# Two-layer trunk: retention, state-space, differential and cross attention, squared-ReLU MLP

A Trainium2 kernel in Tile, and a series of changes to it. Each change is traced through the code, then its result is given.

Activations are kept transposed in `hT` as pairs of a rounded part and a remainder, and `fetch` loads each weight piece into `raw` and splits it into `hi` and `lo`; TensorE sums the products of these parts into PSUM accumulators. `wpiece` hands out pieces in the order of `plan`, with `AHEAD` pieces prefetched and `NHL` slots for the split pairs. Background work (parameter tables, the loads of `self.x`, state-space setup) is written as generators in `self.bg`, and `self.tick` runs their next steps between projection pieces. For layer 0 the generator `self.first` builds `hT0` quarter by quarter inside `proj_pair`. Dependencies are tracked in the order in which the code writes the instructions, so a reader waits only for writers that stand before it.

## The inputs

The reference program's inputs, by name, type and shape:

~~~text
x: float32 [1, 256, 2048]
mem: float32 [1, 256, 2048]
positions: int32 [1, 256]
rel_bias: float32 [32, 8]
w_in: float32 [2, 2048, 5632]
w_out: float32 [2, 2048, 2048]
lam_re: float32 [2, 32, 64]
lam_im: float32 [2, 32, 64]
log_dt: float32 [2, 32]
b_re: float32 [2, 32, 64, 16]
b_im: float32 [2, 32, 64, 16]
c_re: float32 [2, 32, 16, 64]
c_im: float32 [2, 32, 16, 64]
d_skip: float32 [2, 512]
w_glu: float32 [2, 512, 512]
lam_q1: float32 [2, 64]
lam_k1: float32 [2, 64]
lam_q2: float32 [2, 64]
lam_k2: float32 [2, 64]
g_subln: float32 [2, 128]
w_xq: float32 [2, 2048, 512]
w_xkv: float32 [2, 2048, 1024]
w_xo: float32 [2, 512, 2048]
w_up: float32 [2, 2048, 8192]
w_down: float32 [2, 8192, 2048]
g_mix_pre: float32 [2, 2048]
g_mix_post: float32 [2, 2048]
g_mem: float32 [2, 2048]
g_x_pre: float32 [2, 2048]
g_x_post: float32 [2, 2048]
g_mlp_pre: float32 [2, 2048]
g_mlp_post: float32 [2, 2048]
~~~

## The kernel

This version passes the check below. Parts that the changes do not touch are left out, as marked.

~~~python
import math
from contextlib import ExitStack
import concourse.bass as bass
import concourse.tile as tile
from concourse import mybir
from concourse._compat import with_exitstack
F32 = mybir.dt.float32
F32R = mybir.dt.float32r
I32 = mybir.dt.int32
BF16 = mybir.dt.bfloat16
AF = mybir.ActivationFunctionType
ALU = mybir.AluOpType
AX = mybir.AxisListType
PSUM = bass.MemoryType.PSUM
DRAM = bass.MemoryType.DRAM
P = 128
D = 2048
S = 256
NK = D // P
L = 2
FF = 8192
EPS = 1e-6
DH = 8
DKW = 384
C_RQ, C_RK, C_RV, C_RG, C_DV = 0, 1, 2, 3, 4
G_SU, G_DQ, G_DK = 0, 2, 6
# ... lines 27 to 40 left out
class Trunk:
# ... lines 42 to 51 left out
    def nm(self, s):
        self.uid += 1
        return f"{s}_{self.uid}"
    def pool(self, name, bufs=1, space=None, ctx=None, **kw):
        if space is not None:
            kw["space"] = space
        return (ctx or self.ctx).enter_context(self.tc.tile_pool(name=name, bufs=bufs, **kw))
    def sm(self, tag="sm"):
        return self.ps_sm.tile([P, 512], F32, tag="sm", name=self.nm("sm"))
    def tick(self, n=1):
        for _ in range(n):
            while self.bg:
                try:
                    next(self.bg[0])
                    break
                except StopIteration:
                    self.bg.pop(0)
            else:
                return
    def pause(self, n):
        for _ in range(n):
            yield
    def lanes(self, *gens):
        gens = list(gens)
        while gens:
            for g in list(gens):
                if next(g, 0) is not None:
                    gens.remove(g)
                else:
                    yield
    def drain(self, upto=None):
        while self.bg and (upto is None or upto in self.bg):
            self.tick()
    def consts(self):
        nc, i = self.nc, self.i
        cp = self.cp
        pk = cp.tile([P, PK_N], F32, name="pk")
        nc.sync.dma_start(out=pk[:, 0:PK["gT"][1]], in_=i["pk"][:, 0:PK["gT"][1]])
        self.ident, self.gT, self.dsk = (pk[:, PK[n][0]:PK[n][1]] for n in ("ident", "gT", "dsk"))
        self.misc, self.gs = pk[:, PK["misc"][0]:PK["misc"][1]], pk[:, PK["gs"][0]:PK["gs"][1]].rearrange("p (l e) -> p l e", l=L)
        self.mhalf = cp.tile([P, 4], F32, name="mhalf")
        nc.gpsimd.memset(self.mhalf, -0.5)
        self.rest = (pk[:, PK["gT"][1]:PK_N], i["pk"][:, PK["gT"][1]:PK_N])
    def warm_up(self):
        nc = self.nc
        z = self.tmp.tile([P, 512], BF16, tag="junk", name="warm", bufs=1)
        nc.vector.memset(z, 0.0)
        ps = self.sm()
        for _ in range(self.WARM):
            nc.tensor.matmul(ps, lhsT=z[:, 0:P], rhs=z, start=True, stop=True)
        t = self.tmp.tile([P, 4], F32, tag="tiny", name=self.nm("warm"), bufs=8)
        nc.scalar.copy(out=t, in_=self.mhalf)
    def rstd(self, out, ss, scale, n):
        nc = self.nc
        m = self.tmp.tile([P, 4], F32, tag="tiny", name=self.nm("ms"), bufs=8)
        nc.vector.tensor_scalar(m[:, 0:n], ss, scale, EPS, ALU.mult, ALU.add)
        nc.gpsimd.tensor_tensor(out=out, in0=m[:, 0:n], in1=self.mhalf[:, 0:n], op=ALU.pow)
    def square_sum(self, src, accum, n=512):
        j = self.tmp.tile([P, 512], BF16, tag="junk", name=self.nm("junk"), bufs=1)
        self.nc.scalar.activation(j[:, 0:n], src, AF.Square, accum_out=accum)
    def split_act(self, hi, lo, src):
        self.nc.scalar.copy(out=hi, in_=src)
        self.nc.vector.tensor_tensor(out=lo, in0=src, in1=hi.bitcast(F32), op=ALU.subtract)
    def plan(self):
        for l in range(L):
            def chunk(n, c, kps, *pre):
                return [(n, (l, *pre, c, k)) for k in kps]
            for c, k in self.PAIR[l]:
                yield "w_ina", (l, (C_RV, C_RG)[c], k)
            for c in (C_RQ, C_RK):
                yield from chunk("w_ina", c, range(8))
            for half in range(2):
                groups = [] if half else [G_SU, G_SU + 1]
                for g in groups + [G_DQ + 2 * half, G_DQ + 2 * half + 1, G_DK + 2 * half, G_DK + 2 * half + 1]:
                    yield from chunk("w_inb", g, range(4))
# ... lines 127 to 143 left out
    def fetch(self):
        key = next(self.todo, None)
        if key is None:
            return
        src = self.i[key[0]]
        for k in key[1]:
            src = src[k]
        a, b = src.shape[1:]
        raw = self.wp.tile([P, a, b], F32, tag="raw", name=self.nm("raw"), bufs=self.NRAW)
        parts = [raw]
        if self.fresh:
            self.fresh = False
            parts = [raw[:, n:n + 1] for n in range(a)]
            for n in range(a):
                self.nc.scalar.dma_start(out=parts[n], in_=src[:, n:n + 1])
        else:
            self.nc.sync.dma_start(out=raw, in_=src)
        hi = self.wp.tile([P, a, b], F32R, tag="hi", name=self.nm("hi"), bufs=self.NHL)
        lo = self.wp.tile([P, a, b], F32R, tag="lo", name=self.nm("lo"), bufs=self.NHL)
        with self.tc.high_priority(offset=50 if self.rush else 0):
            for n, r in enumerate(parts):
                h, w = (hi, lo) if len(parts) == 1 else (hi[:, n:n + 1], lo[:, n:n + 1])
                self.nc.scalar.copy(out=h, in_=r)
                self.nc.vector.tensor_tensor(out=w, in0=r, in1=h.bitcast(F32), op=ALU.subtract)
        self.have.append((key, hi, lo))
    def wpiece(self, name, *idx):
        while len(self.have) <= self.ahead:
            n = len(self.have)
            self.fetch()
            if len(self.have) == n:
                break
        key, hi, lo = self.have.pop(0)
        assert key == (name, idx), (key, name, idx)
        return hi, lo
    def T8(self, slot, shape, dt=F32R, name="t"):
        return self.tp.tile(shape, dt, tag=f"T{slot}", name=self.nm(name), bufs=1)
    def newT(self, name, first):
        return [self.T8(first + q, [P, 4, 2, S], F32R, name) for q in range(4)]
    def scale_split(self, hT, j, ts_, src, gcol, qs=range(4)):
        for q in qs:
            g = self.gT[:, gcol + 4 * j + q:gcol + 4 * j + q + 1]
            hi = hT[j][:, q, 0, ts_]
            self.nc.scalar.activation(hi, src[:, q, :], AF.Copy, scale=g)
            self.nc.vector.scalar_tensor_tensor(out=hT[j][:, q, 1, ts_], in0=src[:, q, :], scalar=g, in1=hi.bitcast(F32), op0=ALU.mult, op1=ALU.subtract)
    def from_T(self, hT, srcT, gcol, room=None):
        for j in range(4):
            raw = room[j // 2][:, j % 2] if room else self.wp.tile([P, 4, S], F32, tag="raw", name=self.nm("rawT"), bufs=self.NRAW)
            cuts = ((0, 1), (1, 2), (2, 4)) if room and j == 0 else ((0, 4),)
            for c0, c1 in cuts:
                self.nc.sync.dma_start(out=raw[:, c0:c1], in_=srcT[:, 4 * j + c0:4 * j + c1, :])
                with self.tc.high_priority(offset=1000 if room else 0):
                    self.scale_split(hT, j, slice(0, S), raw, gcol, range(c0, c1))
                if j == 0 and c1 < 4 and room:
                    yield
            yield
    def build_T(self, hT, src, t, j, gcol):
        nc = self.nc
        ps = self.sm()
        for q in range(4):
            nc.tensor.transpose(ps[:, q * P:(q + 1) * P], src[:, q * P:(q + 1) * P], self.ident)
        ts_ = slice(t * P, (t + 1) * P)
        self.scale_split(hT, j, ts_, ps.rearrange("p (a b) -> p a b", a=4), gcol)
    def after(self, dst, src):
        self.nc.gpsimd.tensor_copy(dst, (src[:, 0, 0, 0:1] if len(src.shape) == 4 else src[:, 0, 0:1]).bitcast(F32))
    def load_x(self, t):
        for c in range(2):
            cs = slice(c * D // 2, (c + 1) * D // 2)
            self.after(self.x[:, t, cs.start:cs.start + 1], self.hT0[2 + t])
            self.nc.gpsimd.dma_start(out=self.x[:, t, cs], in_=self.i["x"][0, t * P:(t + 1) * P, cs])
    def begin(self):
        par = self.params()
        self.r_x = []
        for n in range(15):
            next(par, None)
            if n in (9, 12):
                self.load_x((n - 9) // 3)
            if n > 12:
                self.r_x.append(self.x_stat(n - 13))
            yield
        yield from par
    def x_stat(self, t):
        ss = self.tmp.tile([P, 4], F32, tag="tiny", name=self.nm("ss"), bufs=8)
        for j in range(4):
            self.square_sum(self.x[:, t, j * 512:(j + 1) * 512], ss[:, j:j + 1])
        return self.total_rstd(ss)
    def total_rstd(self, ss):
        tot = self.tmp.tile([P, 4], F32, tag="tiny", name=self.nm("tot"), bufs=8)
        self.nc.vector.tensor_reduce(out=tot[:, 0:1], in_=ss, axis=AX.X, op=ALU.add)
        r = self.tmp.tile([P, 1], F32, tag="rs", name=self.nm("rs"), bufs=8)
        self.rstd(r, tot[:, 0:1], 1.0 / D, 1)
        return r
    def mm_A(self, a, lhs, kp, w, t, first, last):
        hi, lo = w
        for kk in range(2):
            h = lhs(2 * kp + kk)
            xh, xl = h[:, 0, t * P:(t + 1) * P], h[:, 1, t * P:(t + 1) * P]
            self.nc.tensor.matmul(a, lhsT=xh, rhs=hi[:, kk, :], start=first and kk == 0, stop=False)
            self.nc.tensor.matmul(a, lhsT=xh, rhs=lo[:, kk, :], start=False, stop=False)
            self.nc.tensor.matmul(a, lhsT=xl, rhs=hi[:, kk, :], start=False, stop=last and kk == 1)
    def acc2(self):
        return self.ps_acc.tile([P, 2, 512], F32, tag="acc", name=self.nm("acc"))
    def proj_A(self, lhs, nk, wap, c, sink, arg=None, kps=None, lag=(0, 0)):
        acc = self.acc2()
        kps = kps or list(range(nk // 2))
        n = len(kps)
        ws = {}
        def do(t, p):
            if self.first is not None and p % 2 == 0 and next(self.first, 0) is not None:
                self.first = None
            if p not in ws:
                ws[p] = self.wpiece(*wap, c, kps[p])
            self.mm_A(acc[:, t, :], lhs, kps[p], ws[p], t, p == 0, p == n - 1)
        l0, l1 = lag
        order = []
        p1 = 0
        for p in range(n):
            order.append((0, p))
            behind = l0 if p < n // 2 else l1
            while p1 <= p - behind:
                order.append((1, p1))
                p1 += 1
        for t, p in order:
# ... lines 266 to 272 left out
        if l1:
            sink(acc, arg, 1, 2)
        else:
            sink(acc, arg, 0, 2)
    def proj_pair(self, lhs, wap, cs, sinks, args, pair, lag):
        accs = {}
        ws = {}
        def do(t, n):
            c, k = pair[n]
            if c not in accs:
                accs[c] = self.acc2()
            if t == 0:
                if self.first is not None and c == 0 and k % 2 == 0:
                    for _ in range(1 if k else 3):
                        if self.first is not None and next(self.first, 0) is not None:
                            self.first = None
                ws[n] = self.wpiece(*wap, cs[c], k)
            self.mm_A(accs[c][:, t, :], lhs, k, ws[n], t, k == 0, k == 7)
            if t == 1:
                del ws[n]
                if k == 7:
                    sinks[c](accs[c], args[c], 0, 2)
        done = 0
        for n in range(len(pair)):
            do(0, n)
            while done <= n - (lag if n < 4 else 0):
                do(1, done)
                done += 1
            self.tick(self.nt)
    def proj_B(self, rhs, nk, wap, c, sink, arg=None, split=False, halves=False):
        nc = self.nc
        acc = self.acc2()
        ws = []
        for kp in range(nk // 4):
            w = self.wpiece(*wap, c, kp)
            if split:
                self.mm_Bt(acc, rhs, kp, w, 0, kp == 0, kp == nk // 4 - 1)
                ws.append(w)
            else:
                hi, lo = w
                if halves:
                    for t in range(2):
                        self.mm_Bh(acc[:, t, :], rhs, kp, hi, lo, slice(t * P, (t + 1) * P), kp == 0, kp == nk // 4 - 1)
                    self.tick(self.nt)
                    continue
                for kk in range(4):
                    k = 4 * kp + kk
                    h = rhs(k)
                    for t in range(2):
                        a, cs = acc[:, t, 0:S], slice(t * P, (t + 1) * P)
                        nc.tensor.matmul(a, lhsT=hi[:, kk, cs], rhs=h[:, 0, :], start=(k == 0), stop=False)
                        nc.tensor.matmul(a, lhsT=hi[:, kk, cs], rhs=h[:, 1, :], start=False, stop=False)
                        nc.tensor.matmul(a, lhsT=lo[:, kk, cs], rhs=h[:, 0, :], start=False, stop=(k == nk - 1))
            self.tick(self.nt)
        for kp, w in enumerate(ws):
            self.mm_Bt(acc, rhs, kp, w, 1, kp == 0, kp == nk // 4 - 1)
        if split or halves:
            lo = self.tmp.tile([P, 2, S], F32, tag="f512", name=self.nm("ul"), bufs=2)
            nc.scalar.copy(out=lo, in_=acc[:, :, S:2 * S])
            s = self.tmp.tile([P, 2, S], F32, tag="b512", name=self.nm("us"), bufs=2)
            nc.vector.tensor_tensor(out=s, in0=acc[:, :, 0:S], in1=lo, op=ALU.add)
            sink(s, arg)
        else:
            sink(acc[:, :, 0:S], arg)
    def mm_Bh(self, a, rhs, kp, hi, lo, cs, first, last):
        nc = self.nc
        turned = cs.start > 0 and not first
# ... lines 340 to 346 left out
    def mm_Bt(self, acc, rhs, kp, w, tt, first, last):
        nc = self.nc
        hi, lo = w
        for kk in range(4):
            h = rhs(4 * kp + kk)[:, :, tt * P:(tt + 1) * P]
            for t in range(2):
                a = acc[:, t, 0:512].rearrange("p (u x) -> p u x", u=2)[:, :, tt * P:(tt + 1) * P]
                nc.tensor.matmul(a, lhsT=hi[:, kk, t * P:(t + 1) * P], rhs=h, start=first and kk == 0, stop=False)
                nc.tensor.matmul(a, lhsT=lo[:, kk, t * P:(t + 1) * P], rhs=h, start=False, stop=last and kk == 3)
# ... lines 356 to 394 left out
    def params(self):
# ... lines 396 to 400 left out
            def tile(_, shape, dt, name=None):
                n = 1
                for s_ in shape[1:]:
                    n *= s_
                a = sc[:, used[0]:used[0] + n]
                used[0] += n
                if dt != F32:
                    a = a.bitcast(dt)
                if len(shape) > 2:
                    names = "abcd"[:len(shape) - 1]
                    a = a.rearrange(f"p ({' '.join(names)}) -> p {' '.join(names)}", **{names[k]: shape[k + 1] for k in range(len(names))})
                return a
        wp = Scratch()
        if True:
            pt = wp.tile([P, PT_N], F32)
# ... lines 416 to 422 left out
            dt_ = cp.tile([P, 2, 32], F32, name="tabd")
# ... lines 424 to 429 left out
            w32 = lambda dt=F32, n=32: wp.tile([P, n], dt, name=self.nm("w"))
            kv = self.tp.tile([P, 2048], F32, tag="KV", name="trigw", bufs=1)
            NA = 416
# ... lines 433 to 443 left out
            tb, tc2 = (self.tmp.tile([P, 512], F32, tag="b512", name=n, bufs=2) for n in ("angb", "angc"))
            ang = tb[:, 0:NA]
            posf = wp.tile([P, 2], F32, name="posf")
# ... lines 447 to 455 left out
            self.trig = cp.tile([P, 2, 320], F32, name="trig")
# ... lines 457 to 462 left out
            self.pw = cp.tile([P, 3, 5, 32], F32, name="pw")
# ... lines 464 to 466 left out
            self.m4 = cp.tile([P, 32], F32, name="m4")
# ... lines 468 to 483 left out
            self.fz = cp.tile([P, 2, 32], F32, name="fz")
# ... lines 485 to 492 left out
            self.lam = cp.tile([P, L], F32, name="lam")
            lv = part("lam").rearrange("p (a x) -> p a x", a=4)
            pr4 = self.tmp.tile([P, 2, L, 64], F32, tag="b512", name="lamp", bufs=2)
            for k in range(2):
                v.tensor_tensor(out=pr4[:, k].rearrange("p l d -> p (l d)"), in0=lv[:, 2 * k, :], in1=lv[:, 2 * k + 1, :], op=ALU.mult)
            sd = wp.tile([P, 2, L], F32, name="lams")
            v.tensor_reduce(out=sd, in_=pr4, axis=AX.X, op=ALU.add)
            ed = wp.tile([P, 2, L], F32, name="lame")
# ... lines 501 to 507 left out
    def s5_bufs(self, l):
        if l == 0:
            return [self.T8(4, [P, 2048], F32, "ws"), self.T8(5, [P, 2048], F32, "ws"), self.ws2]
        return [self.s5w.tile([P, 2048], F32, name=self.nm("ws")), self.s5w.tile([P, 2048], F32, name=self.nm("ws")), self.s5w.tile([P, 1664], F32, name=self.nm("ws"))]
    def s5_setup(self, l, gate=None):
# ... lines 513 to 566 left out
        BJ = take(0, 0, na, 2, 4, 2, 16)
# ... lines 568 to 583 left out
        def pcol(U):
            return slice(l * 16 + na * U, l * 16 + na * U + na)
# ... lines 586 to 604 left out
        def rows_of(u):
            return slice(2 * (u % nb), 2 * (u % nb) + 2)
        def stage_b(u):
            ps = pss[u] = self.sm()
            bj = BJ[:, rows_of(u)]
            for a in range(2):
                for r in range(2):
                    k = 2 * a + r
                    nc.tensor.transpose(ps[:, k * P:(k + 1) * P], bj[:, a, r].rearrange("p j g h -> p (j g h)"), self.ident)
                    nc.scalar.copy(out=B3[k].rearrange("p (j x) -> p j x", j=4), in_=bj[:, a, r, 3].rearrange("p g h -> p (g h)").unsqueeze(1).to_broadcast([P, 4, 32]))
        def stage_c(u):
            nc.scalar.copy(out=wtm[u % 2][:, 0:512], in_=pss[u])
            ps = pss[u] = self.sm()
            c5 = C5[:, rows_of(u)]
            for a in range(2):
                for r in range(2):
                    nc.tensor.matmul(ps[:, a * P:(a + 1) * P], lhsT=B3[2 * a + r], rhs=c5[:, a, r, 0:4, :].rearrange("p m h -> p (m h)"), start=(r == 0), stop=(r == 1))
# ... lines 622 to 650 left out
    def su_sink(self, acc, arg):
        dst, f = arg
        for a in range(2):
            self.nc.vector.tensor_tensor(out=dst[:, f + a].rearrange("p j c -> p c j"), in0=acc[:, a, :].rearrange("p (c j) -> p c j", j=4),
                                         in1=self.row.rearrange("p (c j) -> p c j", j=4), op=ALU.mult)
    def s5_relayout(self, suP):
        nc = self.nc
        U4 = self.s5p.tile([P, 16, 64], F32, tag="s4", name=self.nm("U4"), bufs=3)
        d = self.dp.tile([P, 4, 4, 64], F32, name=self.nm("dU"))
        nc.gpsimd.dma_start(out=d, in_=suP)
        dv = d.rearrange("(q r) f j c -> j r f q c", q=4)
        for j in range(4):
            nc.gpsimd.dma_start(out=U4[32 * j:32 * j + 32].rearrange("p (f q) c -> p f q c", q=4), in_=dv[j])
        return U4
    def s5_main(self, l, st):
# ... lines 666 to 672 left out
        GP = p.tile([P, 16, 64], F32, tag="s4", name=self.nm("GP"), bufs=3)
        z, Sts, pss = {}, {}, {}
        def parts(u):
            pp = big[u % 3][:, 0:1280]
            win = pp[:, 0:512].rearrange("p (a r m) -> p a r m", a=2, r=2)
            toe = pp[:, 512:768].rearrange("p (a m) -> p a m", a=2)
            cou = pp[:, 768:1280].rearrange("p (a r m) -> p a r m", a=2, r=2)
            return pp, win, toe, cou
        def load(u):
            nc.sync.dma_start(out=parts(u)[0], in_=self.s5d[l][u])
        def state(u):
# ... lines 684 to 691 left out
            A = p.tile([P, 2, 128], F32, tag="sA", name=self.nm("sA"), bufs=2)
            B = p.tile([P, 2, 128], F32, tag="sB", name=self.nm("sB"), bufs=2)
            vv = p.tile([P, 2, 128], F32, tag="sv", name=self.nm("sv"), bufs=2)
# ... lines 695 to 698 left out
            z = p.tile([P, 2, 128], F32, tag="sv", name=self.nm("sz"), bufs=2)
# ... lines 700 to 704 left out
            A = p.tile([P, 2, 128], F32, tag="sA", name=self.nm("sA"), bufs=2)
            B = p.tile([P, 2, 128], F32, tag="sB", name=self.nm("sB"), bufs=2)
            St = Sts[u] = p.tile([P, 2, 2, 64], F32, tag="sS", name=self.nm("sS"), bufs=2)
# ... lines 708 to 713 left out
        def emit(u):
# ... lines 715 to 723 left out
            t1 = p.tile([P, 128], F32, tag="gl", name=self.nm("gl"), bufs=2)
            nc.scalar.activation(t1, y, AF.Square)
            v.tensor_scalar(t1, t1, 0.044715, 1.0, ALU.mult, ALU.add)
            t2 = p.tile([P, 128], F32, tag="gl", name=self.nm("gl"), bufs=2)
# ... lines 728 to 741 left out
        wg = self.tp.tile([P, 2, 4, 256], F32, tag="KV", name=self.nm("wg"), bufs=1)
        for c in range(2):
            nc.gpsimd.dma_start(out=wg[:, c], in_=self.i["w_glu"][l, c])
        gF = p.tile([P, 4, 4, 64], F32, tag="s4", name=self.nm("gF"), bufs=3)
        d = self.dp.tile([P, 16, 64], F32, name=self.nm("dG"))
# ... lines 747 to 750 left out
        gH = [p.tile([P, 4, S], F32R, tag="s4", name=self.nm("gH"), bufs=3) for _ in range(2)]
# ... lines 752 to 756 left out
        for c in range(2):
# ... lines 758 to 761 left out
            for t in range(2):
# ... lines 763 to 768 left out
                zl = p.tile([P, S], F32, tag="sA", name=self.nm("zl"), bufs=2)
                nc.scalar.activation(zl, ps[:, 0:S], AF.Tanh, scale=0.5)
                v.tensor_scalar(zl, zl, 0.5, 0.5, ALU.mult, ALU.add)
                zz = p.tile([P, S], F32, tag="sB", name=self.nm("zz"), bufs=2)
# ... lines 773 to 777 left out
    def t5(self):
        nc, i = self.nc, self.i
        v = nc.vector
        scr = self.dp.tile([32, 12288], F32, name="t5scr")
        dist = self.dp.tile([4, 12288], BF16, name="t5dist")
        self.biasd = self.dp.tile([DH, P, DKW], F32, name="biasd")
# ... lines 784 to 786 left out
        tb = cp.tile([P, 3, 32], BF16, name="tabs")
# ... lines 788 to 793 left out
        kv = self.tp.tile([P, 2048], F32, tag="KV", name="t5b", bufs=1)
# ... lines 795 to 805 left out
        for part in range(3):
# ... lines 807 to 812 left out
            for half in range(2):
# ... lines 814 to 823 left out
                ev = self.tmp.tile([P, 512], F32, tag="f512", name=self.nm("t5e"), bufs=2)
# ... lines 825 to 828 left out
        BT = kv[:, 0:4 * DKW].rearrange("p (h k) -> p h k", h=4)
        mask = kv[:, 4 * DKW:5 * DKW]
        nc.gpsimd.dma_start(out=mask, in_=i["c_mask"])
        for hp in range(2):
# ... lines 833 to 838 left out
            yield
    def proj_2B(self, hk, w, g, dst):
        for f in range(0, 4, 2):
            self.proj_B(hk, NK, w, g + f // 2, self.scaled, (dst, f, self.row))
    def T4(self, st, dst, t):
        nc = self.nc
        ps = self.sm()
        for q in range(4):
            nc.tensor.transpose(ps[:, q * P:(q + 1) * P], st[:, q * P:(q + 1) * P], self.ident)
        nc.scalar.copy(out=dst[:, :, t * P:(t + 1) * P], in_=ps.rearrange("p (a b) -> p a b", a=4))
    def diff_heads(self, l, srcs, yds):
# ... lines 850 to 854 left out
        def probs(hh):
            bias = p.tile([P, DKW], F32, tag="bias", name=self.nm("bias"), bufs=2)
            nc.gpsimd.dma_start(out=bias, in_=self.biasd[hh])
            e = es[hh] = p.tile([P, 2, DKW], F32, tag="e", name=self.nm("e"), bufs=2)
            nm = p.tile([P, 2, 2], F32, tag="nm", name=self.nm("nm"), bufs=3)
            sm = p.tile([P, 2, 2], F32, tag="smx", name=self.nm("smx"), bufs=3)
# ... lines 861 to 873 left out
            rc = p.tile([P, 2, 2], F32, tag="rc", name=self.nm("rc"), bufs=3)
# ... lines 875 to 880 left out
        def turn(hh):
            e = es.pop(hh)
            ps = self.sm()
            for k in range(3):
                nc.tensor.transpose(ps[:, k * P:(k + 1) * P], e[:, 0, k * P:(k + 1) * P], self.ident)
            pT = pTs[hh] = p.tile([P, DKW], F32, tag="pT", name=self.nm("pT"), bufs=2)
            nc.scalar.copy(out=pT, in_=ps[:, 0:DKW])
        def apply(hh):
# ... lines 889 to 895 left out
            ss = p.tile([P, 2], F32, tag="oss", name=self.nm("oss"), bufs=3)
            for t in range(2):
                self.square_sum(po[:, t * P:(t + 1) * P], ss[:, t:t + 1], P)
            r = p.tile([P, 2], F32, tag="orr", name=self.nm("orr"), bufs=3)
            self.rstd(r, ss, 1.0 / P, 2)
            o = os_[hh] = p.tile([P, 2, P], F32, tag="o", name=self.nm("o"), bufs=1)
            for t in range(2):
                v.scalar_tensor_tensor(out=o[:, t, :], in0=po[:, t * P:(t + 1) * P], scalar=r[:, t:t + 1], in1=self.gs[:, l, :], op0=ALU.mult, op1=ALU.mult)
        def put(hh):
            o = os_.pop(hh)
            ps = self.sm()
            for t in range(2):
                nc.tensor.transpose(ps[:, t * P:(t + 1) * P], o[:, t, :], self.ident)
            self.split_act(yds[hh // 4][:, hh % 4, 0, :], yds[hh // 4][:, hh % 4, 1, :], ps[:, 0:S])
# ... lines 910 to 917 left out
    def rope(self, acc, dst, t0=0, t1=2):
# ... lines 919 to 921 left out
        for t in range(2):
            a = self.tmp.tile([P, 8, 64], F32, tag="b512", name=self.nm("ra"), bufs=2)
            b = self.tmp.tile([P, 8, 64], F32, tag="b512", name=self.nm("rb"), bufs=2)
# ... lines 925 to 927 left out
            o = self.mixp.tile([P, 512], F32, tag="st", name=self.nm("st"), bufs=2)
# ... lines 929 to 933 left out
        def turn():
            for t in range(2):
                self.T4(outs[t], dst, t)
                yield
        self.bg.insert(0, turn())
    def ret_heads(self, l, qT, kT, rv, rg, st):
# ... lines 940 to 945 left out
        def score(h):
            ps = self.sm()
            nc.tensor.matmul(ps[:, 0:S], lhsT=kT[:, h, 0:P], rhs=qT[:, h, :], start=True, stop=True)
            nc.tensor.matmul(ps[:, S:S + P], lhsT=kT[:, h, P:S], rhs=qT[:, h, P:S], start=True, stop=True)
            pt = pts[h] = p.tile([P, DKW], F32, tag="pT", name=self.nm("pt"), bufs=2)
            v.tensor_tensor(out=pt[:, 0:S], in0=ps[:, 0:S], in1=self.dec[:, h, :], op=ALU.mult)
            v.tensor_tensor(out=pt[:, S:S + P], in0=ps[:, S:S + P], in1=self.dec[:, h, 0:P], op=ALU.mult)
        def apply(h):
            pt = pts.pop(h)
            hs = slice(h * P, h * P + P)
            nc.tensor.matmul(po[0][:, hs], lhsT=pt[:, 0:P], rhs=rv[:, 0, hs], start=True, stop=True)
            nc.tensor.matmul(po[1][:, hs], lhsT=pt[:, P:S], rhs=rv[:, 0, hs], start=True, stop=False)
            nc.tensor.matmul(po[1][:, hs], lhsT=pt[:, S:S + P], rhs=rv[:, 1, hs], start=False, stop=True)
# ... lines 959 to 965 left out
        for t in range(2):
            ss = p.tile([P, 4], F32, tag="rss", name=self.nm("rss"), bufs=2)
            for h in range(4):
                self.square_sum(po[t][:, h * P:(h + 1) * P], ss[:, h:h + 1], P)
            r = p.tile([P, 4], F32, tag="rrr", name=self.nm("rrr"), bufs=2)
            self.rstd(r, ss, 1.0 / P, 4)
            o = self.mixp.tile([P, 512], F32, tag="st", name=self.nm("st"), bufs=2)
# ... lines 973 to 981 left out
    def silu(self, acc, dst, t0=0, t1=2):
        nc = self.nc
        v = nc.vector
        for t in range(2):
            e = self.tmp.tile([P, 512], F32, tag="b512", name=self.nm("se"), bufs=2)
            h = self.dfp.tile([P, 1], F32, name=self.nm("hrx"))
# ... lines 988 to 991 left out
    def post_sink(self, acc, arg, t0, t1):
        c, = arg
        nc = self.nc
        for t in range(t0, t1):
            self.square_sum(acc[:, t, :], self.yss[:, t, c:c + 1])
        cs = slice(c * 512, (c + 1) * 512)
        nc.vector.tensor_tensor(out=self.y[:, t0:t1, cs], in0=acc[:, t0:t1, :], in1=self.gpost[:, cs].unsqueeze(1).to_broadcast([P, t1 - t0, 512]), op=ALU.mult)
    def begin_post(self, gname, l):
        self.y = self.yp.tile([P, 2, D], F32, tag="y", name=self.nm("y"))
        self.gpost = self.yp.tile([P, D], F32, tag="gp", name=self.nm("gp"))
        self.nc.sync.dma_start(out=self.gpost, in_=self.i[gname][l:l + 1, :].to_broadcast([P, D]))
        self.yss = self.tmp.tile([P, 2, 4], F32, tag="yss", name=self.nm("yss"), bufs=2)
    def residual(self, t, rfix=None):
# ... lines 1005 to 1008 left out
        else:
            r2 = self.tmp.tile([P, 1], F32, tag="rs", name=self.nm("r2"), bufs=8)
            v.tensor_tensor(out=r2, in0=rfix, in1=rfix, op=ALU.mult)
            r4 = self.tmp.tile([P, 1], F32, tag="rs", name=self.nm("r4"), bufs=8)
            v.tensor_scalar(r4, r2, r2, 1.0 / D, ALU.mult, ALU.mult)
            tot = self.tmp.tile([P, 4], F32, tag="tiny", name=self.nm("tot"), bufs=8)
            v.tensor_reduce(out=tot[:, 0:1], in_=self.yss[:, t, :], axis=AX.X, op=ALU.add)
            r = self.tmp.tile([P, 1], F32, tag="rs", name=self.nm("rs"), bufs=8)
            self.rstd(r, tot[:, 0:1], r4, 1)
            v.tensor_tensor(out=r, in0=r, in1=r2, op=ALU.mult)
        for j in range(4):
            cs = slice(j * 512, (j + 1) * 512)
            v.scalar_tensor_tensor(out=self.x[:, t, cs], in0=self.y[:, t, cs], scalar=r, in1=self.x[:, t, cs], op0=ALU.mult, op1=ALU.add)
            yield j
    def residual_then_T(self, hT, gcol, rfix=None, late=False):
        rs = []
        for t in range(2):
            with self.tc.high_priority(offset=1000):
                for j in self.residual(t, None if rfix is None else rfix[t]):
                    self.build_T(hT, self.x[:, t, j * 512:(j + 1) * 512], t, j, gcol)
            if not late:
                rs.append(self.stat_of(t))
        return rs
    def stat_of(self, t, gate=None):
        ss = self.tmp.tile([P, 4], F32, tag="tiny", name=self.nm("ss"), bufs=8)
        if gate is not None:
            self.after(ss[:, 0:1], gate)
        for j in range(4):
            self.square_sum(self.x[:, t, j * 512:(j + 1) * 512], ss[:, j:j + 1])
        return self.total_rstd(ss)
    def row_of(self, dst, cols):
        nc = self.nc
        ones = self.tmp.tile([P, 2, P], F32, tag="b512", name=self.nm("ones"), bufs=2)
        nc.vector.memset(ones[:, 0, :], 1.0)
        ps = self.sm()
        for t in range(2):
            nc.vector.tensor_scalar(ones[:, 1, :], self.ident, cols[t], None, ALU.mult)
            nc.tensor.matmul(ps[:, t * P:(t + 1) * P], lhsT=ones[:, 0, :], rhs=ones[:, 1, :], start=True, stop=True)
        nc.scalar.copy(out=dst, in_=ps[:, 0:S])
    def mem_stat(self):
        nc = self.nc
        self.rmem = self.cp.tile([P, 2], F32, name="rmem")
        for t in range(2):
            ss = self.tmp.tile([P, 4], F32, tag="tiny", name=self.nm("ss"), bufs=8)
            m = self.tp.tile([P, 2048], F32, tag="KV", name=self.nm("mem"), bufs=1)
# ... lines 1054 to 1061 left out
    def plain(self, acc, arg):
        dst, f = arg
        self.nc.scalar.copy(out=dst[:, f:f + 2, :], in_=acc)
    def scaled(self, acc, arg):
        dst, f, row = arg
        self.nc.vector.tensor_tensor(out=dst[:, f:f + 2, :], in0=acc, in1=row.unsqueeze(1).to_broadcast([P, 2, S]), op=ALU.mult)
    def cross_scores(self, l, qT, rx):
# ... lines 1069 to 1072 left out
        for t in range(2):
            sc = p.tile([P, 1], F32, tag="sc", name=self.nm("sc"), bufs=2)
            v.tensor_scalar(sc, rx[t], 128 ** -0.5, None, ALU.mult)
            mx = p.tile([P, 4], F32, tag="mx", name=self.nm("mx"), bufs=2)
            se = p.tile([P, 4], F32, tag="se", name=self.nm("se"), bufs=2)
            es = []
            for hp in range(2):
# ... lines 1080 to 1086 left out
                e = p.tile([P, 2, S], F32, tag="xe", name=self.nm("xe"), bufs=4)
# ... lines 1088 to 1094 left out
    def cross_T(self, soft):
# ... lines 1096 to 1098 left out
        for t in range(2):
            eT = p.tile([P, 4, 2, P], F32, tag="eT", name=self.nm("eT"), bufs=2)
# ... lines 1101 to 1110 left out
    def cross_out(self, soft, eTs, xyT):
# ... lines 1112 to 1114 left out
        for t in range(2):
# ... lines 1116 to 1120 left out
            o = p.tile([P, 512], F32, tag="xe", name=self.nm("xo"), bufs=4)
# ... lines 1122 to 1147 left out
    def up_sink(self, s, arg):
        ut, = arg
        nc = self.nc
        v = nc.vector
        u = self.tmp.tile([P, 2, S], F32, tag="f512", name=self.nm("uu"), bufs=2)
        nc.vector.scalar_tensor_tensor(out=u, in0=s, scalar=0.0, in1=s, op0=ALU.max, op1=ALU.mult)
        self.split_act(ut[:, :, 0, :], ut[:, :, 1, :], u)
# ... lines 1155 to 1168 left out
    def mlp(self, l, hT, rm):
        i = self.i
        for sc in range(4):
            uts = []
            for g in range(8):
                if g % 2 == 0:
                    uts.append(self.T8(4 + g // 2, [P, 4, 2, S], F32R, "uT"))
                self.proj_B(lambda k: hT[k // 4][:, k % 4], NK, ("w_up", l), sc * 8 + g, self.up_sink, (uts[-1][:, 2 * (g % 2):2 * (g % 2) + 2],), split=(sc == 0 and g == 0), halves=True)
            if sc == 0 and not rm:
                for t in range(2):
                    r = self.cp.tile([P, 1], F32, tag="rm", name=self.nm("rm"), bufs=2)
                    self.nc.vector.tensor_copy(r, self.stat_of(t, uts[0]))
                    rm.append(r)
            if sc == 0 and l + 1 < L:
                self.bg.append(self.s5_setup(l + 1, uts[0]))
            for c in range(4):
                self.proj_A(lambda k: uts[k // 4][:, k % 4], 16, ("w_down", l, sc), c, self.down_sink, (sc, c),
                            lag=(0, self.LAG) if (sc, c) == (3, 3) else (0, 0))
    def layer(self, l, hT):
        nc, i = self.nc, self.i
        v = nc.vector
        hk = lambda k: hT[k // 4][:, k % 4]
        w, wb = ("w_ina", l), ("w_inb", l)
        tk = self.TICKS[l]
        self.ahead = self.AHEAD[0 if l == 0 else 1]
        self.rush = l == 0
        self.nt = tk[0]
        with ExitStack() as mx:
            self.mixp = self.pool("mix", ctx=mx, reuse_waits="tile")
            def new(tag):
                return self.mixp.tile([P, 4, S], F32, tag=tag, name=self.nm(tag), bufs=2)
            def vsink(acc, dst, t0, t1):
                for t in range(t0, t1):
                    nc.scalar.activation(dst[:, t, :], acc[:, t, :], AF.Copy, scale=self.r_x[t])
            with ExitStack() as rp:
                self.dfp = self.pool("rp", ctx=rp, reuse_waits="tile")
                self.dec = self.dfp.tile([P, 4, S], F32, name=self.nm("dec"))
                self.csr = self.dfp.tile([P, 2, 2, 64], F32, name=self.nm("csr"))
                rq, rk, rv = new("dq"), new("dk"), new("dv")
                rvv = rv.rearrange("p (t x) c -> p t (x c)", t=2)
                rg = self.dfp.tile([P, 2, 512], F32, tag="rg", name=self.nm("rg"))
                self.rv0 = rvv
                def rvsink(acc, dst, t0, t1):
                    for t in range(t0, t1):
                        nc.scalar.copy(out=dst[:, t, :], in_=acc[:, t, :])
                self.proj_pair(hk, w, (C_RV, C_RG), (rvsink, self.silu), (rvv, rg), self.PAIR[l], 0 if l == 0 else self.LAG)
                self.after(self.dec[:, 0, 0:1], rvv)
                nc.gpsimd.dma_start(out=self.dec, in_=i["c_dec"])
                self.nt = tk[1]
                if self.par is not None:
                    self.drain(self.par)
                    self.par = None
                for t in range(2):
                    v.tensor_scalar(self.csr[:, :, t], self.trig[:, :, t * 64:(t + 1) * 64], self.r_x[t], None, ALU.mult)
                self.proj_A(hk, NK, w, C_RQ, self.rope, rq)
                for t in range(2):
                    v.tensor_scalar(self.csr[:, :, t], self.csr[:, :, t], self.r_x[t], None, ALU.mult)
                self.nt = tk[5]
                self.proj_A(hk, NK, w, C_RK, self.rope, rk)
                self.row_of(self.row, self.r_x)
                st = {}
                self.bg.append(self.ret_heads(l, rq, rk, rvv, rg, st))
                self.nt = tk[2]
                suP = new("dv").rearrange("p f (j c) -> p f j c", j=4)
                for f in range(0, 4, 2):
                    self.proj_B(hk, NK, wb, G_SU + f // 2, self.su_sink, (suP, f))
                self.drain()
            self.nt = tk[3]
            self.rush = False
            self.ahead = self.AHEAD[2]
            with ExitStack() as s5:
                self.s5p = self.pool("s5", ctx=s5, reuse_waits="tile")
                st["U4"] = self.s5_relayout(suP)
                gen = self.s5_main(l, st)
                self.bg.append(gen)
                if l == 0:
                    gen = self.bg[-1] = self.lanes(gen, self.t5())
                dq, dk, dv = new("dq"), new("dk"), new("dv")
                dvv = dv.rearrange("p (t x) c -> p t (x c)", t=2)
                self.proj_2B(hk, wb, G_DQ, dq)
                self.proj_2B(hk, wb, G_DK, dk)
                self.proj_A(hk, NK, w, C_DV, vsink, dvv)
                self.drain(gen)
            self.nt = tk[4]
# ... lines 1253 to 1274 left out
        with ExitStack() as cx:
# ... lines 1276 to 1288 left out
            kv = self.tp.tile([P, 2, 1024], F32, tag="KV", name=self.nm("kv"), bufs=1)
# ... lines 1290 to 1297 left out
            qT = self.xp.tile([P, 4, S], F32, name=self.nm("xq"))
# ... lines 1299 to 1303 left out
            def xvsink(acc, *_):
                for t in range(2):
                    nc.scalar.activation(self.vx[:, t, :], acc[:, t, :], AF.Copy, scale=self.rmem[:, t:t + 1])
# ... lines 1307 to 1312 left out
            rm = self.residual_then_T(hm, 64 + l * 16, late=True)
        with ExitStack() as cx:
            self.yp = self.pool("yp2", ctx=cx, reuse_waits="tile")
            self.s5w = self.pool("s5w", ctx=cx, reuse_waits="tile")
# ... lines 1317 to 1320 left out
            if l + 1 < L:
                hT = self.newT("hT", 0)
                self.r_x = self.residual_then_T(hT, (l + 1) * 16, rm)
                return hT
            for t in range(2):
                for j in self.residual(t, rm[t]):
                    cs = slice(j * 512, (j + 1) * 512)
                    nc.sync.dma_start(out=self.out[0, t * P:(t + 1) * P, cs], in_=self.x[:, t, cs])
    LAG = 4
    WARM = 16
    PAIR = ([(c, k) for k in range(5) for c in range(2)] + [(0, 5), (0, 6), (1, 5), (0, 7), (1, 6), (1, 7)], [(c, k) for c in range(2) for k in range(8)])
    DIFF = [(4 * h, 4 * h + 2, 4 * h + 3, 4 * h + 6) for h in range(4)] + [(16, 19, 25, 27), (18, 21, 27, 29), (25, 27, 29, 31), (27, 29, 31, 33)]
    KO, KD = [2, 3, 0, 1, 4, 5], [6, 7]
    AHEAD = (2, 2, 2, 2, 2, 2, 2)
    TICKS = ((1, 1, 2, 2, 1, 2), (1, 1, 1, 1, 1, 1))
    NRAW, NHL = 3, 5
    def run(self):
# ... lines 1338 to 1345 left out
        self.x = self.cp.tile([P, 2, D], F32, name="x")
        self.row = self.cp.tile([P, S], F32, name="row")
        self.s5d = [[self.dp.tile([P, 1280], F32, name=f"s5d_{l}_{u}") for u in range(8)] for l in range(L)]
        self.rotd = [self.dp.tile([P, 8, 2, 128], F32, name=f"rotd_{l}") for l in range(L)]
        self.consts()
        self.warm_up()
        hT = self.newT("hT", 0)
        self.hT0 = hT
        self.first = self.from_T(hT, self.i["xT"], 0, [self.T8(4 + c, [P, 2, 4, S], F32, "xr") for c in range(2)])
        self.ws2 = self.T8(7, [P, 2048], F32, "ws2")
        self.par = self.begin()
        self.bg += [self.par, self.s5_setup(0), self.mem_stat()]
        for l in range(L):
            hT = self.layer(l, hT)
@with_exitstack
def kernel_body(ctx: ExitStack, tc: tile.TileContext, ins: dict, out: bass.AP):
    Trunk(ctx, tc, ins, out).run()
_INS = ['x', 'mem', 'positions', 'rel_bias', 'w_in', 'w_out', 'lam_re', 'lam_im', 'log_dt', 'b_re', 'b_im',
# ... lines 1364 to 1366 left out
_OUTS = [((1, 256, 2048), 'float32')]
def spans(items):
    out, o = {}, 0
    for n, w in items:
        out[n] = (o, o + w)
        o += w
    return out, o
PK, PK_N = spans([("ident", 128), ("gT", 128), ("dsk", 32), ("misc", 8), ("gs", 256)])
PT, PT_N = spans([("inv", 64), ("lre", 32), ("lim", 32), ("ldt", 32), ("lam", 512), ("bdm", 32), ("tab", 16)])
IP_N = 322
def layouts(x):
# ... lines 1378 to 1381 left out
    def tile_a(w):
        *b, k, n = w.shape
        w = w.reshape(*b, k // 256, 2, P, n // 512, 512)
        m = len(b)
        return np.ascontiguousarray(w.transpose(*range(m), m + 3, m, m + 2, m + 1, m + 4))
    def tile_b(w):
        *b, k, n = w.shape
        w = w.reshape(*b, k // 512, 4, P, n // 256, 256)
        m = len(b)
        return np.ascontiguousarray(w.transpose(*range(m), m + 3, m, m + 2, m + 1, m + 4))
# ... lines 1392 to 1408 left out
    dsk = np.tile(x["d_skip"].reshape(L * 16, 32).T, (4, 1))
# ... lines 1410 to 1413 left out
    misc[:, 1] = np.tile(np.array(lo, f), 4)
    gs = np.tile(x["g_subln"].reshape(1, L * P), (P, 1))
    out["pk"] = np.concatenate([np.eye(P, dtype=f), gT, dsk, misc, gs], axis=1)
    inv = np.tile((10000.0 ** (-np.arange(64) / 64)).astype(f)[None, :], (P, 1))
    lre, lim = (x[n].reshape(L * 16, P).T for n in ("lam_re", "lam_im"))
    ldt = np.repeat(x["log_dt"].reshape(L * 16, 2).T, 64, axis=0)
    lam = np.tile(np.concatenate([x[n].reshape(1, L * 64) for n in ("lam_q1", "lam_k1", "lam_q2", "lam_k2")], axis=1), (P, 1))
    bdm = np.repeat((row[:, None] // 32 == np.arange(4)[None, :]).astype(f), 8, axis=1)
    tab = np.tile(x["rel_bias"], (4, 1))
    tab1 = np.tile(np.concatenate([np.zeros((1, DH), f), x["rel_bias"][0:31]]), (4, 1))
    out["pt"] = np.concatenate([inv, lre, lim, ldt, lam, bdm, tab, tab1], axis=1)
    pos = x["positions"]
    posk = np.tile(pos, (P, 1))
# ... lines 1427 to 1439 left out
def kernel(**inputs):
# ... lines 1441 to 1448 left out
    for name, a in host.items():
        arrays[f"in_{name}_dram"] = a
        args[name] = nc.dram_tensor(f"in_{name}_dram", a.shape, _mybir.dt.from_np(a.dtype), kind="ExternalInput").ap()
    shape, dtype = _OUTS[0]
    out = nc.dram_tensor("out_0_dram", shape, _mybir.dt.from_np(_np.dtype(dtype)), kind="ExternalOutput").ap()
# ... lines 1454 to 1458 left out
~~~

## The check

Each version is built for the chip and then run in the instruction-level simulator with its race detector on. The run must end, and the outputs must be finite and agree with the reference within bounds. A version can fail by a data race (a PSUM bank conflict among them), a semaphore race, a deadlock, NaN or inf, wrong values, a read of memory that it has not written, or a refusal by the build. The simulator fills memory that was never written with NaN and refuses most reads of bytes that still belong to an earlier tile. Tile gives a tile its slot at its first write; tiles of one tag take their slots in the order in which the code first writes them, while other ready work may be reordered; a deadlock over slots is found when the kernel is built.

## Change 1, to the kernel above

~~~diff
--- before.py
+++ after.py
@@ -116,7 +116,7 @@
         for l in range(L):
             def chunk(n, c, kps, *pre):
                 return [(n, (l, *pre, c, k)) for k in kps]
-            for c, k in self.PAIR[l]:
+            for c, k in self.PAIR:
                 yield "w_ina", (l, (C_RV, C_RG)[c], k)
             for c in (C_RQ, C_RK):
                 yield from chunk("w_ina", c, range(8))
@@ -206,19 +206,19 @@
     def after(self, dst, src):
         self.nc.gpsimd.tensor_copy(dst, (src[:, 0, 0, 0:1] if len(src.shape) == 4 else src[:, 0, 0:1]).bitcast(F32))
     def load_x(self, t):
+        self.after(self.x[:, t, 0:1], self.hT0[3])
         for c in range(2):
             cs = slice(c * D // 2, (c + 1) * D // 2)
-            self.after(self.x[:, t, cs.start:cs.start + 1], self.hT0[2 + t])
             self.nc.gpsimd.dma_start(out=self.x[:, t, cs], in_=self.i["x"][0, t * P:(t + 1) * P, cs])
     def begin(self):
         par = self.params()
         self.r_x = []
-        for n in range(15):
+        for n in range(12):
             next(par, None)
-            if n in (9, 12):
-                self.load_x((n - 9) // 3)
-            if n > 12:
-                self.r_x.append(self.x_stat(n - 13))
+            if n in (6, 8):
+                self.load_x((n - 6) // 2)
+            if n > 9:
+                self.r_x.append(self.x_stat(n - 10))
             yield
         yield from par
     def x_stat(self, t):
@@ -274,13 +274,11 @@
             sink(acc, arg, 1, 2)
         else:
             sink(acc, arg, 0, 2)
-    def proj_pair(self, lhs, wap, cs, sinks, args, pair, lag):
-        accs = {}
+    def proj_pair(self, lhs, wap, cs, sinks, args, lag):
+        accs = [self.acc2(), self.acc2()]
         ws = {}
         def do(t, n):
-            c, k = pair[n]
-            if c not in accs:
-                accs[c] = self.acc2()
+            c, k = self.PAIR[n]
             if t == 0:
                 if self.first is not None and c == 0 and k % 2 == 0:
                     for _ in range(1 if k else 3):
@@ -293,9 +291,9 @@
                 if k == 7:
                     sinks[c](accs[c], args[c], 0, 2)
         done = 0
-        for n in range(len(pair)):
+        for n in range(len(self.PAIR)):
             do(0, n)
-            while done <= n - (lag if n < 4 else 0):
+            while done <= n - (lag if n < len(self.PAIR) // 2 else 0):
                 do(1, done)
                 done += 1
             self.tick(self.nt)
@@ -1211,7 +1209,7 @@
                 def rvsink(acc, dst, t0, t1):
                     for t in range(t0, t1):
                         nc.scalar.copy(out=dst[:, t, :], in_=acc[:, t, :])
-                self.proj_pair(hk, w, (C_RV, C_RG), (rvsink, self.silu), (rvv, rg), self.PAIR[l], 0 if l == 0 else self.LAG)
+                self.proj_pair(hk, w, (C_RV, C_RG), (rvsink, self.silu), (rvv, rg), 0 if l == 0 else self.LAG)
                 self.after(self.dec[:, 0, 0:1], rvv)
                 nc.gpsimd.dma_start(out=self.dec, in_=i["c_dec"])
                 self.nt = tk[1]
@@ -1327,8 +1325,8 @@
                     cs = slice(j * 512, (j + 1) * 512)
                     nc.sync.dma_start(out=self.out[0, t * P:(t + 1) * P, cs], in_=self.x[:, t, cs])
     LAG = 4
-    WARM = 16
-    PAIR = ([(c, k) for k in range(5) for c in range(2)] + [(0, 5), (0, 6), (1, 5), (0, 7), (1, 6), (1, 7)], [(c, k) for c in range(2) for k in range(8)])
+    WARM = 9
+    PAIR = [(c, k) for k in range(5) for c in range(2)] + [(0, 5), (0, 6), (1, 5), (0, 7), (1, 6), (1, 7)]
     DIFF = [(4 * h, 4 * h + 2, 4 * h + 3, 4 * h + 6) for h in range(4)] + [(16, 19, 25, 27), (18, 21, 27, 29), (25, 27, 29, 31), (27, 29, 31, 33)]
     KO, KD = [2, 3, 0, 1, 4, 5], [6, 7]
     AHEAD = (2, 2, 2, 2, 2, 2, 2)
~~~

The change shares one `PAIR` list between layers, allocates both accumulators at the start of `proj_pair`, lengthens its lag window, lowers `WARM`, and moves `load_x` earlier in `begin` with one gate on `self.hT0[3]`. Two things are to be checked: whether `from_T` writes `hT0[3]` before `after` reads it in code order, and whether the `hi`/`lo` pieces held in `ws` fit `NHL` slots without a circular wait.

`self.first` is `from_T`, and `do(0, n)` steps it only where `c == 0 and k % 2 == 0`. At n = 0 it takes three steps, and the cuts `((0, 1), (1, 2), (2, 4))` spend all three on `hT0[0]`. Then `(0, 2)` at n = 4 writes `hT0[1]`, `(0, 4)` at n = 8 writes `hT0[2]`, and `(0, 6)` at n = 11 writes `hT0[3]`.

`TICKS[0][0]` is 1, so `self.tick(self.nt)` after index n runs step n of `begin`. Step 6 calls `load_x(0)`, and `self.after(self.x[:, t, 0:1], self.hT0[3])` reads `hT0[3]` five indices before its first write. No earlier writer exists to wait for, so never-written bytes are read; step 8 repeats this for t = 1. On a chip the transfer would overwrite that column, so no wrong value would remain there, but the simulator's rule is broken.

In layer 1 the lag of 4 leaves pieces n - 4 to n in `ws`: five, against `NHL` = 5. Piece n + 1 waits for `do(1, n - 4)`, which needs no piece beyond n, so no circle forms there.

Verdict: it reads memory that it has not written, or goes out of bounds.

Result: the version read memory that it had not written, or went out of bounds.

~~~text
RuntimeError: Attempt to read data for sbuf tensor hT_6_116 (id: 15) accessed memory that's uninitialized
~~~

## Change 2, to the kernel above

~~~diff
--- before.py
+++ after.py
@@ -116,7 +116,7 @@
         for l in range(L):
             def chunk(n, c, kps, *pre):
                 return [(n, (l, *pre, c, k)) for k in kps]
-            for c, k in self.PAIR[l]:
+            for c, k in self.PAIR:
                 yield "w_ina", (l, (C_RV, C_RG)[c], k)
             for c in (C_RQ, C_RK):
                 yield from chunk("w_ina", c, range(8))
@@ -206,9 +206,9 @@
     def after(self, dst, src):
         self.nc.gpsimd.tensor_copy(dst, (src[:, 0, 0, 0:1] if len(src.shape) == 4 else src[:, 0, 0:1]).bitcast(F32))
     def load_x(self, t):
+        self.after(self.x[:, t, 0:1], self.hT0[2 + t])
         for c in range(2):
             cs = slice(c * D // 2, (c + 1) * D // 2)
-            self.after(self.x[:, t, cs.start:cs.start + 1], self.hT0[2 + t])
             self.nc.gpsimd.dma_start(out=self.x[:, t, cs], in_=self.i["x"][0, t * P:(t + 1) * P, cs])
     def begin(self):
         par = self.params()
@@ -274,13 +274,11 @@
             sink(acc, arg, 1, 2)
         else:
             sink(acc, arg, 0, 2)
-    def proj_pair(self, lhs, wap, cs, sinks, args, pair, lag):
-        accs = {}
+    def proj_pair(self, lhs, wap, cs, sinks, args, lag):
+        accs = [self.acc2(), self.acc2()]
         ws = {}
         def do(t, n):
-            c, k = pair[n]
-            if c not in accs:
-                accs[c] = self.acc2()
+            c, k = self.PAIR[n]
             if t == 0:
                 if self.first is not None and c == 0 and k % 2 == 0:
                     for _ in range(1 if k else 3):
@@ -293,9 +291,9 @@
                 if k == 7:
                     sinks[c](accs[c], args[c], 0, 2)
         done = 0
-        for n in range(len(pair)):
+        for n in range(len(self.PAIR)):
             do(0, n)
-            while done <= n - (lag if n < 4 else 0):
+            while done <= n - (lag if n < len(self.PAIR) // 2 else 0):
                 do(1, done)
                 done += 1
             self.tick(self.nt)
@@ -1211,7 +1209,7 @@
                 def rvsink(acc, dst, t0, t1):
                     for t in range(t0, t1):
                         nc.scalar.copy(out=dst[:, t, :], in_=acc[:, t, :])
-                self.proj_pair(hk, w, (C_RV, C_RG), (rvsink, self.silu), (rvv, rg), self.PAIR[l], 0 if l == 0 else self.LAG)
+                self.proj_pair(hk, w, (C_RV, C_RG), (rvsink, self.silu), (rvv, rg), 0 if l == 0 else self.LAG)
                 self.after(self.dec[:, 0, 0:1], rvv)
                 nc.gpsimd.dma_start(out=self.dec, in_=i["c_dec"])
                 self.nt = tk[1]
@@ -1327,8 +1325,8 @@
                     cs = slice(j * 512, (j + 1) * 512)
                     nc.sync.dma_start(out=self.out[0, t * P:(t + 1) * P, cs], in_=self.x[:, t, cs])
     LAG = 4
-    WARM = 16
-    PAIR = ([(c, k) for k in range(5) for c in range(2)] + [(0, 5), (0, 6), (1, 5), (0, 7), (1, 6), (1, 7)], [(c, k) for c in range(2) for k in range(8)])
+    WARM = 9
+    PAIR = [(c, k) for k in range(5) for c in range(2)] + [(0, 5), (0, 6), (1, 5), (0, 7), (1, 6), (1, 7)]
     DIFF = [(4 * h, 4 * h + 2, 4 * h + 3, 4 * h + 6) for h in range(4)] + [(16, 19, 25, 27), (18, 21, 27, 29), (25, 27, 29, 31), (27, 29, 31, 33)]
     KO, KD = [2, 3, 0, 1, 4, 5], [6, 7]
     AHEAD = (2, 2, 2, 2, 2, 2, 2)
~~~

The change uses one interleaved `PAIR` list for both layers, allocates both accumulators at the start of `proj_pair`, widens its lag window, lowers `WARM`, and gates each `load_x` call once. Two things are to be checked: whether layer 1's lagged pieces in `ws` leave `hi`/`lo` slots that free in the order `fetch` needs, and whether the second column half of `self.x` needs no gate of its own.

`LAG` is 4, and in layer 1 it now applies for n < 8. Iteration n runs `do(0, n)` and then `do(1, n - 4)`, so `ws` peaks at pieces n - 4 to n: five, against `NHL` = 5. `wpiece` at n also fetches piece n + 2, which needs the slot of piece n - 3. `do(1, n - 3)` frees it and stands behind `do(0, n + 1)`, which needs no piece beyond n + 1. Every wait points to older pieces, so no circle forms; at n = 8 pieces 4 to 8 drain. `plan` and `do` read one `PAIR`, so the keys agree.

`from_T` writes `hT0[2]` at n = 8 and `hT0[3]` at n = 11, ahead of the gates in steps 9 and 12. Each gate writes column 0 of its row block, and the transfer of columns 0 to 1023 overlaps it and follows. Columns 1024 to 2047 have no earlier writer or reader. `x_stat` in steps 13 and 14 stands after both transfers and waits for them, so the second half needs no gate.

Verdict: it passes the check.

Result: the version passed the check.

## Change 3, to the kernel above

~~~diff
--- before.py
+++ after.py
@@ -179,8 +179,8 @@
         return self.tp.tile(shape, dt, tag=f"T{slot}", name=self.nm(name), bufs=1)
     def newT(self, name, first):
         return [self.T8(first + q, [P, 4, 2, S], F32R, name) for q in range(4)]
-    def scale_split(self, hT, j, ts_, src, gcol, qs=range(4)):
-        for q in qs:
+    def scale_split(self, hT, j, ts_, src, gcol):
+        for q in range(4):
             g = self.gT[:, gcol + 4 * j + q:gcol + 4 * j + q + 1]
             hi = hT[j][:, q, 0, ts_]
             self.nc.scalar.activation(hi, src[:, q, :], AF.Copy, scale=g)
@@ -188,13 +188,9 @@
     def from_T(self, hT, srcT, gcol, room=None):
         for j in range(4):
             raw = room[j // 2][:, j % 2] if room else self.wp.tile([P, 4, S], F32, tag="raw", name=self.nm("rawT"), bufs=self.NRAW)
-            cuts = ((0, 1), (1, 2), (2, 4)) if room and j == 0 else ((0, 4),)
-            for c0, c1 in cuts:
-                self.nc.sync.dma_start(out=raw[:, c0:c1], in_=srcT[:, 4 * j + c0:4 * j + c1, :])
-                with self.tc.high_priority(offset=1000 if room else 0):
-                    self.scale_split(hT, j, slice(0, S), raw, gcol, range(c0, c1))
-                if j == 0 and c1 < 4 and room:
-                    yield
+            self.nc.sync.dma_start(out=raw, in_=srcT[:, 4 * j:4 * j + 4, :])
+            with self.tc.high_priority(offset=1000 if room else 0):
+                self.scale_split(hT, j, slice(0, S), raw, gcol)
             yield
     def build_T(self, hT, src, t, j, gcol):
         nc = self.nc
@@ -206,10 +202,8 @@
     def after(self, dst, src):
         self.nc.gpsimd.tensor_copy(dst, (src[:, 0, 0, 0:1] if len(src.shape) == 4 else src[:, 0, 0:1]).bitcast(F32))
     def load_x(self, t):
-        for c in range(2):
-            cs = slice(c * D // 2, (c + 1) * D // 2)
-            self.after(self.x[:, t, cs.start:cs.start + 1], self.hT0[2 + t])
-            self.nc.gpsimd.dma_start(out=self.x[:, t, cs], in_=self.i["x"][0, t * P:(t + 1) * P, cs])
+        self.after(self.x[:, t, 0:1], self.hT0[2 + t])
+        self.nc.sync.dma_start(out=self.x[:, t, :], in_=self.i["x"][0, t * P:(t + 1) * P, :])
     def begin(self):
         par = self.params()
         self.r_x = []
~~~

The change makes `from_T` load and split each quarter whole with one yield, and makes `load_x` fetch a row block in one transfer on the sync queue. Two things are to be checked: whether the steps of `self.first` write each `hT0` quarter before `mm_A` or `after` reads it, and whether the gated `self.x` transfer never blocks a sync-queue load on which its own gate depends.

`from_T` now yields once per quarter, while `for _ in range(1 if k else 3):` is unchanged. At n = 0 the three steps write `hT0[0]`, `hT0[1]` and `hT0[2]`; `(0, 2)` at n = 4 writes `hT0[3]`. `mm_A` reads quarter `k // 4` of block 2 * kp + kk, so quarter 3 is first read at kp = 6, n = 11. The gates run in steps 9 and 12 of `begin`, after the writes at indices 0 and 4. `range(4)` covers all q, so every quarter stands complete before its readers.

`load_x` copies one element of `hT0[2 + t]` into column 0 on GpSimd, and the sync transfer overlaps that column. By the Trainium skill's "DMA: Bandwidth & Descriptors" the semaphore wait sits on the issuing sequencer, so it holds back later sync loads. The gate's chain is the loads of `raw` and of `gT`, the activation into `hi`, the copy, and then the transfer. Each is a dependency of the next, so any order the scheduler emits puts those loads ahead of the transfer on the queue. The transfer cannot block its own gate.

Verdict: it passes the check.

Result: the version passed the check.

## Change 4, on top of change 3

~~~diff
--- before.py
+++ after.py
@@ -150,21 +150,12 @@
             src = src[k]
         a, b = src.shape[1:]
         raw = self.wp.tile([P, a, b], F32, tag="raw", name=self.nm("raw"), bufs=self.NRAW)
-        parts = [raw]
-        if self.fresh:
-            self.fresh = False
-            parts = [raw[:, n:n + 1] for n in range(a)]
-            for n in range(a):
-                self.nc.scalar.dma_start(out=parts[n], in_=src[:, n:n + 1])
-        else:
-            self.nc.sync.dma_start(out=raw, in_=src)
+        self.nc.sync.dma_start(out=raw, in_=src)
         hi = self.wp.tile([P, a, b], F32R, tag="hi", name=self.nm("hi"), bufs=self.NHL)
         lo = self.wp.tile([P, a, b], F32R, tag="lo", name=self.nm("lo"), bufs=self.NHL)
         with self.tc.high_priority(offset=50 if self.rush else 0):
-            for n, r in enumerate(parts):
-                h, w = (hi, lo) if len(parts) == 1 else (hi[:, n:n + 1], lo[:, n:n + 1])
-                self.nc.scalar.copy(out=h, in_=r)
-                self.nc.vector.tensor_tensor(out=w, in0=r, in1=h.bitcast(F32), op=ALU.subtract)
+            self.nc.scalar.copy(out=hi, in_=raw)
+            self.nc.vector.tensor_tensor(out=lo, in0=raw, in1=hi.bitcast(F32), op=ALU.subtract)
         self.have.append((key, hi, lo))
     def wpiece(self, name, *idx):
         while len(self.have) <= self.ahead:
@@ -209,8 +200,8 @@
         self.r_x = []
         for n in range(15):
             next(par, None)
-            if n in (9, 12):
-                self.load_x((n - 9) // 3)
+            if n in (8, 12):
+                self.load_x((n - 8) // 4)
             if n > 12:
                 self.r_x.append(self.x_stat(n - 13))
             yield
~~~

The change makes `fetch` load and split every weight piece whole through the sync queue, dropping the `fresh` branch, and moves the first `load_x` from step 9 to step 8 of `begin`. Two things are to be checked: whether the single transfer and split fill all of `raw`, `hi` and `lo` before `mm_A` reads them, and whether `hT0[2]` is written before step 8's `after` reads it.

`raw`, `hi` and `lo` all have shape `[P, a, b]` from `src.shape[1:]`; `tile_a` makes that 2 by 512. `self.nc.sync.dma_start(out=raw, in_=src)` covers all of it, `scalar.copy` writes all of `hi`, and the subtraction reads `raw` and `hi` and writes all of `lo`. The piece enters `self.have` after these lines, and `wpiece` pops it before `mm_A` reads `hi[:, kk, :]` and `lo[:, kk, :]` for kk 0 and 1. Every element read has an earlier writer, and the tracked dependencies make TensorE wait for it.

In the version it starts from, `from_T` yields once per quarter, and n = 0 takes three steps. `hT0[2]` is therefore written at index 0 and `hT0[3]` at index 4. One tick per index puts step 8 after index 8, where `(n - 8) // 4` is 0 and the gate reads `hT0[2]`. Step 12 gives 1 and reads `hT0[3]`. The calls of `x_stat` in steps 13 and 14 still follow both transfers, so each gate and each statistic reads written bytes.

Verdict: it passes the check.

Result: the version passed the check.

## Change 5, on top of change 2

~~~diff
--- before.py
+++ after.py
@@ -213,12 +213,12 @@
     def begin(self):
         par = self.params()
         self.r_x = []
-        for n in range(15):
+        for n in range(12):
             next(par, None)
-            if n in (9, 12):
-                self.load_x((n - 9) // 3)
-            if n > 12:
-                self.r_x.append(self.x_stat(n - 13))
+            if n in (6, 8):
+                self.load_x((n - 6) // 2)
+            if n > 9:
+                self.r_x.append(self.x_stat(n - 10))
             yield
         yield from par
     def x_stat(self, t):
~~~

The change shortens the loop in `begin` from 15 steps to 12, calling `load_x` at steps 6 and 8 and `x_stat` at steps 10 and 11. Two things are to be checked: whether `from_T` has written `hT0[2]` and `hT0[3]` in code order before `after` reads them at those steps, and whether each `x_stat` follows the loads of its part of `self.x`.

In the version it starts from, `from_T` cuts quarter 0 into `((0, 1), (1, 2), (2, 4))`, so the three steps at n = 0 write only `hT0[0]`. The remaining steps come at `(0, 2)`, n = 4, for `hT0[1]`; at `(0, 4)`, n = 8, for `hT0[2]`; and at `(0, 6)`, n = 11, for `hT0[3]`. Step n of `begin` runs in the tick after index n, because `TICKS[0][0]` is 1 and `self.par` heads `self.bg`.

Step 6 calls `load_x(0)`, and `self.after(self.x[:, t, 0:1], self.hT0[2 + t])` reads `hT0[2]` two indices before its first write. The read has no writer to wait for and takes bytes never filled. Step 8 holds the same fault for `hT0[3]`, three indices early; step 6 is met first. The copied column is overwritten by the transfer, so a chip would lose only the delay, but the simulator's rule is broken.

`x_stat` stands in steps 10 and 11, after the loads of steps 6 and 8, so that order holds and does not decide.

Verdict: it reads memory that it has not written, or goes out of bounds.

Result: the version read memory that it had not written, or went out of bounds.

~~~text
RuntimeError: Attempt to read data for sbuf tensor hT_5_115 (id: 14) accessed memory that's uninitialized
~~~
